# A change to a kernel

A Trainium2 kernel in Tile. Each change is traced through the code before it is run; then its result is given, and at the end why.

## The inputs

From the reference program:

~~~python
D_MODEL = 1024
BATCH = 1
SEQ = 512
DEPTH = 1
GRID_W = 64
CTX_LEN = 256
EPS = 1e-6
MIX_WIDTH = D_MODEL
MLA_HEADS = 8
MLA_NOPE = 64
MLA_ROPE = 32
MLA_V = 64
MLA_Q_RANK = 256
MLA_KV_RANK = 128
MLA_WIDTH = MLA_HEADS * MLA_V
LRU_WIDTH = MIX_WIDTH - MLA_WIDTH
LRU_BLOCKS = 8
LRU_BLOCK = LRU_WIDTH // LRU_BLOCKS
CONV_W = 4
CONV_LEFT = 2
RG_C = 8.0
ROPE_BASE = 10000.0
ROPE_AXIS = MLA_ROPE // 2
ATTN_SCALE = (MLA_NOPE + MLA_ROPE) ** -0.5
Q_BLOCK = 128
COL_Q = 0
COL_KV = COL_Q + MLA_Q_RANK
COL_KR = COL_KV + MLA_KV_RANK
COL_LRU_X = COL_KR + MLA_ROPE
COL_LRU_G = COL_LRU_X + LRU_WIDTH
IN_COLS = COL_LRU_G + LRU_WIDTH
N_EXPERTS = 64
TOP_K = 8
N_GROUPS = 8
TOPK_GROUPS = 4
EXPERT_FF = 256
SHARED_FF = 256
ROUTED_SCALE = 2.5
DISPATCH_BLOCK = 256
kernel_name = "hymba_mla_rglru_moe_dit_layer"
~~~

The reference program's inputs, by name, type and shape:

~~~text
x: float32 [1, 512, 1024]
c: float32 [1, 1024]
ctx: float32 [1, 256, 1024]
c_ctx: float32 [1024]
w_mod: float32 [1, 1024, 6144]
b_mod: float32 [1, 6144]
norm_mix_g: float32 [1, 1024]
w_in: float32 [1, 1024, 1440]
q_norm_g: float32 [1, 256]
w_q_up: float32 [1, 256, 768]
kv_norm_g: float32 [1, 128]
w_kv_up: float32 [1, 128, 1024]
conv_w: float32 [1, 4, 512]
conv_b: float32 [1, 512]
lru_w_a: float32 [1, 2, 8, 64, 64]
lru_b_a: float32 [1, 2, 512]
lru_w_x: float32 [1, 2, 8, 64, 64]
lru_b_x: float32 [1, 2, 512]
lru_lambda: float32 [1, 2, 512]
w_out: float32 [1, 1024, 1024]
norm_ffn_g: float32 [1, 1024]
router_w: float32 [1, 1024, 64]
router_bias: float32 [1, 64]
exp_w_gate: float32 [1, 64, 1024, 256]
exp_w_up: float32 [1, 64, 1024, 256]
exp_w_down: float32 [1, 64, 256, 1024]
sh_w_gate: float32 [1, 1024, 256]
sh_w_up: float32 [1, 1024, 256]
sh_w_down: float32 [1, 256, 1024]
final_norm_g: float32 [1024]
~~~

## The kernel

This version passes the check below. Parts that the changes do not touch are left out, as marked.

~~~python
from contextlib import ExitStack
import concourse.bass as bass
import concourse.tile as tile
from concourse import mybir
from concourse.bass import ds
from concourse.masks import make_identity
F32 = mybir.dt.float32
F32R = mybir.dt.float32r
BF = mybir.dt.bfloat16
I32 = mybir.dt.int32
AF = mybir.ActivationFunctionType
OP = mybir.AluOpType
AX = mybir.AxisListType
PSUM = bass.MemoryType.PSUM
DRAM = bass.MemoryType.DRAM
P = 128
D = 1024
KT = D // P
S = 512
SC = 256
ST = S + SC
NT = S // P
NTA = ST // P
H = 8
NOPE = 64
ROPE = 32
DQK = NOPE + ROPE
QR = 256
KVR = 128
C_KV = QR
C_KR = QR + KVR
C_LX = C_KR + ROPE
LW = 512
C_LG = C_LX + LW
LT = LW // P
E = 64
TOPK = 8
FF = 256
EPS = 1e-6
SCALE = DQK ** -0.5
ROUTED_SCALE = 2.5
CONV_W = 4
GC = (2.0 / 3.141592653589793) ** 0.5
XP = 2 + S + 1 + 2 + SC + 1
UL = XP - 3
UC0 = S + 3
NF = 3
CAPS = ([(128, 128), (128, 64, 32), (128, 64), (128, 32), (128, 29), (128, 20), (128, 13), (128,), (128,), (123,),
         (118,), (113,), (108,), (105,), (64, 32), (64, 32), (64, 31), (64, 29), (64, 27), (64, 26), (64, 24), (64, 23),
         (64, 21), (64, 20), (64, 18), (64, 16), (64, 14), (64, 12), (64, 10), (64, 9)]
        + [(n,) for n in (64, 64, 64, 64, 64, 63, 62, 60, 59, 58, 56, 55, 54, 52, 51, 49, 48, 47, 46, 44, 43, 41, 39,
                          32, 32, 32, 32, 32, 30, 27, 24)] + [(128,)] * NF)
CAPS = [sum(32 if n <= 32 else 64 if n <= 64 else 128 for n in c) for c in CAPS]
NOV = 96
PRI = {
    "fout": 630, "frs": 500, "fsq": 290, "gates_ew": -152, "gates_pe": 133, "lgp": -2, "mod1": 1926,
    "norm1": -105, "norm2": 270, "prep_k": 1088, "prep_q": 812, "qproj": -26, "rope": -235,
    "scan": -1327, "sgu": -27, "small_params": -378, "smul": -125, "split_q": -98, "stage_at": 165,
    "stage_down": 809, "stage_gather": 80, "stage_sel": -470, "stage_trans": 58, "upd": 60, "vproj": 590
}
ENG = {
    "aT": "A", "asq": "D", "fx0": "D", "fx1": "D", "fx2": "P", "fx3": "P", "g0.h": "A", "g0.l": "P",
    "g1.h": "A", "g1.l": "D", "g2.h": "D", "g2.l": "P", "g3.h": "P", "g3.l": "P", "gw.h": "P",
    "gw.l": "P", "h2": "D", "h2T": "A", "hm": "P", "ht0": "D", "ht1": "A", "kr0.h": "P", "kr0.l": "P",
    "kr1.h": "D", "kr1.l": "P", "krh": "A", "krl": "D", "kvn.h": "A", "kvn.l": "D", "l0.h": "A",
    "l0.l": "D", "l1.h": "D", "l1.l": "P", "l2.h": "D", "l2.l": "P", "l3.h": "P", "l3.l": "P",
    "lg1": "P", "lg2": "D", "pk": "A", "pt0": "A", "pt1": "A", "qf": "A", "qn.h": "D", "qn.l": "P",
    "qr": "P", "qr0": "D", "rs": "D", "sT": "A", "sb": "D", "sgT": "A", "sq.h": "A", "sq.l": "D",
    "tb": "D", "u.h": "D", "u.l": "D", "vs": "A", "wk.h": "A", "wk.l": "D", "wkv.h": "P", "wkv.l": "P",
# ... lines 70 to 80 stand in the diff
FAR = 4096
def rope_tables():
    import numpy as np
    n = np.arange(S)
    pos = np.stack([n // 64, n % 64], axis=0).astype(np.float32)
    inv = (np.float32(10000.0) ** (-np.arange(0, 16, 2, dtype=np.float32) / np.float32(16))).astype(np.float32)
    t = np.zeros((64, S), np.float32)
    for a in range(2):
        for half in range(2):
            for j in range(8):
                ang = pos[a] * inv[j]
                r = a * 16 + half * 8 + j
                t[r] = np.cos(ang)
                t[32 + r] = np.sin(ang) * (1.0 if half else -1.0)
    return t
def tile_kernel(tc, x, c, ctx, c_ctx, w_mod, b_mod, norm_mix_g, w_in, q_norm_g, w_q_up, kv_norm_g, w_kv_up,
                conv_w, conv_b, lru_w_a, lru_b_a, lru_w_x, lru_b_x, lru_lambda, w_out, norm_ffn_g,
                router_w, router_bias, exp_w_gate, exp_w_up, exp_w_down, sh_w_gate, sh_w_up, sh_w_down,
                final_norm_g, rope_t, out, caps=None, dbg=None):
    nc = tc.nc
    caps = CAPS if caps is None else caps
    dbg = dbg or {}
    root = ExitStack()
    root.enter_context(tc.manual_schedule(engines={mybir.EngineType.SP}))
    PE, ACT, DVE, POOL, SP = nc.tensor, nc.scalar, nc.vector, nc.gpsimd, nc.sync
    cst = root.enter_context(tc.tile_pool(name="cst", bufs=1))
    dram = root.enter_context(tc.tile_pool(name="dram", bufs=1, space=DRAM))
    h2d = dram.tile([S, D], F32, name="h2d")
    acc = dram.tile([S + P, D], F32, name="acc")
    yd = dram.tile([S * TOPK, D], F32, name="yd")
    def pick(name, default):
        return {"A": ACT, "D": DVE, "P": POOL}[ENG.get(name, default)]
    def cp(name, default, dst, src):
        e = pick(name, default)
        (e.copy if e is ACT else e.tensor_copy)(dst, src)
    def after(ins, other, reason):
        tc.add_manual_dep(ins, other.name, mybir.DependencyInfo(mybir.DependencyClass.Sync, mybir.DependencyReason.DATA),
                          reason=reason)
    def prio(name):
        def deco(f):
            def g(*args, **kw):
                off = PRI.get(name, 0)
                if not off:
                    return f(*args, **kw)
                with tc.high_priority(offset=off):
                    return f(*args, **kw)
            return g
        return deco
    def dump(name, sb, view=None):
        if name in dbg:
            SP.dma_start(dbg[name] if view is None else view(dbg[name]), sb)
    ident = cst.tile([P, P], F32, name="ident")
    make_identity(nc, ident)
    ones = cst.tile([P, P], F32, name="ones")
    DVE.memset(ones, 1.0)
    def rsqrt(pool, dst, src, n, name):
        t = pool.tile([P, n], I32, name=name + "i", bufs=1)
        DVE.tensor_scalar(t, src.bitcast(I32), 1, None, op0=OP.logical_shift_right)
        t2 = pool.tile([P, n], I32, name=name + "j", bufs=1)
        DVE.tensor_scalar(t2, t, -1.0, float(0x5F3759DF), op0=OP.mult, op1=OP.add)
        y = t2.bitcast(F32)
        a = pool.tile([P, n], F32, name=name + "a", bufs=1)
        b = pool.tile([P, n], F32, name=name + "b", bufs=1)
        for it in range(3):
            DVE.tensor_tensor(a, y, y, op=OP.mult)
            DVE.scalar_tensor_tensor(b, a, -0.5, src, op0=OP.mult, op1=OP.mult)
            o = dst
            DVE.scalar_tensor_tensor(o, b, 1.5, y, op0=OP.add, op1=OP.mult)
            y = o
    st_K, st_B, st_A, st_H, st_L, st_P = (ExitStack() for _ in range(6))
    cs2 = st_K.enter_context(tc.tile_pool(name="cs2", bufs=1))
    tab = cs2.tile([P, S], F32, name="tab")
    prow = tab[:, 0:P]
    pcol = cs2.tile([P, 64], F32, name="pcol")
    POOL.memset(prow[0:64], 0.0)
    r0 = 0
    col = {}
    for nm, src, n in (("gmix", norm_mix_g[0].rearrange("(k p) -> k p", p=P), 8),
                       ("qg", q_norm_g[0].rearrange("(k p) -> k p", p=P), 2),
                       ("kvg", kv_norm_g[0].rearrange("(k p) -> k p", p=P), 1),
# ... lines 161 to 184 left out
    DVE.tensor_scalar(cth, cth, 0.5, 0.5, op0=OP.mult, op1=OP.add)
# ... lines 186 to 191 left out
    ps = st_P.enter_context(tc.tile_pool(name="psm", bufs=1, space=PSUM))
    pK = st_K.enter_context(tc.tile_pool(name="pK", bufs=1))
# ... lines 194 to 198 left out
    pB = st_B.enter_context(tc.tile_pool(name="pB", bufs=1))
    pA = st_A.enter_context(tc.tile_pool(name="pA", bufs=1))
    hH = pA.tile([P, KT, ST], F32R, name="hH")
    hL = pA.tile([P, KT, ST], F32R, name="hL")
    pH = st_H.enter_context(tc.tile_pool(name="pH", bufs=1))
# ... lines 204 to 211 left out
    def split(hi, lo, src, name):
        cp(name + ".h", "A", hi, src)
        pick(name + ".l", "D").tensor_tensor(lo, src, hi.bitcast(F32), op=OP.subtract)
# ... lines 215 to 305 left out
    def mm3(p, wt, k, first, last, lat=True, cx=True):
        hv, lv = wt
        for i, (w, m) in enumerate(((hv, hH), (hv, hL), (lv, hH))):
            st, sp = first and i == 0, last and i == 2
# ... lines 310 to 366 left out
    pZ = st_Z.enter_context(tc.tile_pool(name="pZ", bufs=1, side="right"))
    pL = st_L.enter_context(tc.tile_pool(name="pL", bufs=1, side="right"))
# ... lines 369 to 418 left out
    def small_params():
# ... lines 420 to 423 left out
        DVE.tensor_scalar(sm[0], sm[1], 2.0, None, op0=OP.add)
        DVE.reciprocal(sm[2], sm[0])
        DVE.tensor_tensor(sm[0], sm[1], sm[2], op=OP.mult)
        DVE.tensor_tensor(sm[1], sm[0], sm[0], op=OP.mult)
# ... lines 428 to 430 left out
        DVE.scalar_tensor_tensor(sm[2], sm[2], 1.0, sm[0], op0=OP.add, op1=OP.mult)
        DVE.tensor_scalar(sm[3], lam, -1.0, 0.0, op0=OP.mult, op1=OP.max)
        DVE.scalar_tensor_tensor(sm[3], sm[2], 2.0, sm[3], op0=OP.mult, op1=OP.add)
        DVE.tensor_scalar(spp, sm[3], 4.0, None, op0=OP.mult)
# ... lines 435 to 446 left out
    A, B, W = {}, {}, {}
# ... lines 448 to 472 left out
    def gates_ew(i, d, zs):
# ... lines 474 to 483 left out
        DVE.scalar_tensor_tensor(tx, tx, 1.0, us[i], op0=OP.add, op1=OP.mult)
        DVE.scalar_tensor_tensor(w, w, 1.0, ta, op0=OP.add, op1=OP.mult)
        A[i, d], W[i, d], B[i, d] = a, w, tx
# ... lines 487 to 490 left out
    def scan(i, d):
        a, b = A[i, d], B[i, d]
# ... lines 493 to 534 left out
    wg = wtile(C4, 0, "g0")
# ... lines 536 to 559 left out
        DVE.scalar_tensor_tensor(x_, h_, 1.0, x_, op0=OP.add, op1=OP.mult)
# ... lines 561 to 628 left out
    pT = st_T.enter_context(tc.tile_pool(name="pT", bufs=1))
# ... lines 630 to 638 left out
    def vproj(t):
# ... lines 640 to 642 left out
        cp("vs", "A", vsb[:, t].rearrange("p h d -> p (h d)"), p[:, 0:512])
    @prio("prep_kr")
    def prep_kr(i):
        for hh in range(2):
            cp("krh", "A", kHt[i][64:96, hh, :], krF[64:96, :])
            pick("krl", "D").tensor_tensor(kLt[i][64:96, hh, :], krF[64:96, :], kHt[i][64:96, hh, :].bitcast(F32), op=OP.subtract)
    @prio("prep_k")
    def prep_k(i, cx, p):
# ... lines 651 to 654 left out
        for hh in range(2):
            pv_ = p[64 * hh:64 * hh + 64, 0:c1 - c0]
            cp("pk", "A", kh[0:64, hh, c0:c1], pv_)
            DVE.tensor_tensor(kl[0:64, hh, c0:c1], pv_, kh[0:64, hh, c0:c1].bitcast(F32), op=OP.subtract)
    @prio("prep_q")
    def prep_q(i, hh, p, qf, rt, eng):
# ... lines 661 to 664 left out
        cp("qf", "A", qf, p)
        eng.tensor_tensor(rt[64:96, :], qf[64:96, :], tab[64:96, :], op=OP.mult)
        eng.tensor_tensor(qf[64:96, :], qf[96:128, :], tab[96:128, :], op=OP.mult)
        eng.tensor_tensor(qf[64:96, :], qf[64:96, :], rt[64:96, :], op=OP.add)
# ... lines 669 to 702 left out
    ps = st_P.enter_context(tc.tile_pool(name="psa", bufs=1, space=PSUM))
    pT2 = st_T2.enter_context(tc.tile_pool(name="pT2", bufs=1))
# ... lines 705 to 725 left out
        pm = pT2.tile([P, ST], F32, tag="P", name="P", bufs=2)
# ... lines 727 to 729 left out
    def scale(u):
        DVE.reciprocal(SM[u][:, 1:2], SM[u][:, 1:2])
        DVE.tensor_scalar(Pm[u], Pm[u], SM[u][:, 1:2], None, op0=OP.mult)
    @prio("trans")
    def trans(u):
        pt = pT2.tile([P, NTA, P], F32, tag="PT", name="PT", bufs=3)
        for hf in range(2):
# ... lines 737 to 741 left out
            cp(f"pt{hf}", "A", o, p[:, 0:3 * P])
# ... lines 743 to 761 left out
    for n, u in enumerate(units):
# ... lines 763 to 773 left out
        elif n == LT:
# ... lines 775 to 778 left out
            pW0 = root.enter_context(tc.tile_pool(name="pW0", bufs=1, side="right"))
            yH = pW0.tile([P, KT, S], F32R, tag="g0", name="yH")
# ... lines 781 to 801 left out
    pW1 = root.enter_context(tc.tile_pool(name="pW1", bufs=1, side="right"))
# ... lines 803 to 816 left out
    ps = st_X.enter_context(tc.tile_pool(name="pso", bufs=1, space=PSUM))
# ... lines 818 to 823 left out
    pW2 = root.enter_context(tc.tile_pool(name="pW2", bufs=1, side="right"))
    pR = root.enter_context(tc.tile_pool(name="pR", bufs=1))
    pE = root.enter_context(tc.tile_pool(name="pE", bufs=1))
    pO = st_O.enter_context(tc.tile_pool(name="pO", bufs=1))
# ... lines 828 to 830 left out
        return pE.tile([P, n], F32, tag=tag, name=name, bufs=b)
# ... lines 832 to 857 left out
    g2b = pR.tile([P, D], F32, name="g2b")
    brd(g2b, 6)
    jj = pR.tile([P, 8, 8], F32, name="jj")
    POOL.iota(jj, pattern=[[-1, 8], [1, 8]], base=0, channel_multiplier=0, allow_small_or_imprecise_dtypes=True)
    POOL.tensor_scalar(jj, jj, 0.0, None, op0=OP.is_lt)
    jj32 = pR.tile([P, NT, 8, 8], F32, name="jj32")
    POOL.tensor_copy(jj32, jj[:, None].to_broadcast([P, NT, 8, 8]))
    onb = pR.tile([P, P], BF, name="onb")
    POOL.memset(onb, 1.0)
    ltri = pR.tile([P, P], BF, name="ltri")
    POOL.memset(ltri, 1.0)
    POOL.affine_select(out=ltri, in_=ltri, pattern=[[1, P]], compare_op=OP.is_gt, fill=0.0, base=0, channel_multiplier=-1)
    ir = pR.tile([P, P], F32, name="ir")
    POOL.iota(ir, pattern=[[1, P]], base=0, channel_multiplier=0, allow_small_or_imprecise_dtypes=True)
    ic = pR.tile([P, 1], F32, name="ic")
    POOL.iota(ic, pattern=[[0, 1]], base=0, channel_multiplier=1, allow_small_or_imprecise_dtypes=True)
    isf = pR.tile([P, E], F32, name="isf")
    POOL.tensor_scalar(isf, ir[:, 0:E], float(NF), None, op0=OP.is_ge)
    spad = pR.tile([P, 1], F32, name="spad")
    POOL.tensor_scalar(spad, ic, float(S), None, op0=OP.add)
    icf = pR.tile([P, 1], F32, name="icf")
    POOL.tensor_scalar(icf, ic, float(NF), None, op0=OP.is_ge)
    posR = pR.tile([P, NT, E], F32, name="posR")
    V = pR.tile([P, NT, E, 7], BF, name="V")
# ... lines 882 to 909 left out
    DVE.scalar_tensor_tensor(A2, A2, 1.0, gfb, op0=OP.add, op1=OP.mult)
# ... lines 911 to 930 left out
    def tr2(t):
# ... lines 932 to 934 left out
        cp("h2T", "A", h2T[:, :, t * P:(t + 1) * P], p.rearrange("p (k t) -> p k t", k=KT))
# ... lines 936 to 959 left out
    order = ORDER
    GS, DS, NW = (5, 0, 1, 4, 2, 3), (0, 1, 2, 3, 4, 5), 6
# ... lines 962 to 978 left out
    blocks, at = [], 0
    for n, r in enumerate(order):
        if n >= E - LATE:
            assert caps[r] <= P
            at = 0
        for u in range(0, caps[r], 32):
            if at % P == 0:
                b = Blk()
                b.q, b.units, b.dyn, b.late = len(blocks), [], None, False
                blocks.append(b)
            blocks[-1].units.append((n, r, u))
            at += 32
    for b in blocks:
        ns = [u[0] for u in b.units]
        w = 128 if len(set(ns)) == 1 else 64 if len(ns) == 4 and ns[0] == ns[1] and ns[2] == ns[3] else 32
        b.tiles = [(c, min(w, 32 * len(ns) - c)) + b.units[c // 32] for c in range(0, 32 * len(ns), w)]
# ... lines 995 to 1001 left out
    for b in blocks[-LATE:]:
        b.late = True
    loads, seen, last = [], set(), {}
    for b in blocks:
# ... lines 1006 to 1008 left out
        for u in b.units:
            last[u[0]] = b.q
    loads = loads[:2 * NW] + sorted(loads[2 * NW:], key=lambda z: (z[2], z[1] == "d"))
    XS = NX - NW
# ... lines 1013 to 1025 left out
    def load_upto(m):
        while loads:
            n, what, _ = loads[0]
            r = order[n]
            if n > m or r < E - NF and "routed" not in state or n >= NW and last[prev[n]] > state[what]:
                return
            loads.pop(0)
            if n not in eid:
                eid[n] = r - (E - NF) if r >= E - NF else SP.value_load(eids[0:1, r:r + 1], min_val=0, max_val=E - 1)
# ... lines 1035 to 1051 left out
    st_M = ExitStack()
    st_M.enter_context(tc.manual_schedule(engines={mybir.EngineType.PE}))
# ... lines 1054 to 1062 left out
    DVE.tensor_scalar(scr, scr, 0.5, 0.5, op0=OP.mult, op1=OP.add)
# ... lines 1064 to 1071 left out
    DVE.tensor_reduce(m1, selg, axis=AX.X, op=OP.max)
    DVE.tensor_tensor(eq, selg, m1[:, :, None].to_broadcast(G), op=OP.is_equal)
    DVE.scalar_tensor_tensor(se, eq, -1e30, selg, op0=OP.mult, op1=OP.add)
    DVE.tensor_reduce(m2, se, axis=AX.X, op=OP.max)
    DVE.tensor_reduce(cn, eq, axis=AX.X, op=OP.add)
    DVE.tensor_scalar(cn, cn, 1.5, -1e30, op0=OP.is_lt, op1=OP.mult)
    DVE.tensor_tensor(cn, cn, m1, op=OP.add)
    DVE.tensor_tensor(m2, m2, cn, op=OP.max)
    DVE.tensor_tensor(m1, m1, m2, op=OP.add)
# ... lines 1081 to 1086 left out
    DVE.tensor_tensor(gt, gi, go, op=OP.is_gt)
    DVE.tensor_tensor(ge, gi, go, op=OP.is_equal)
    DVE.tensor_tensor(ge, ge, jj32, op=OP.mult)
    DVE.tensor_tensor(gt, gt, ge, op=OP.add)
    DVE.tensor_reduce(cn, eq, axis=AX.X, op=OP.add)
# ... lines 1092 to 1096 left out
        DVE.max(out=m8[:, t, :], in_=sel[:, t, :])
        DVE.match_replace(out=rep[:, t, :], in_to_replace=m8[:, t, :], in_values=sel[:, t, :], imm_value=-3e38)
    ch = pO.tile(T4, BF, name="ch")
    DVE.tensor_tensor(ch, sel, rep, op=OP.not_equal)
# ... lines 1101 to 1107 left out
    key = pO.tile([P, E], F32, name="key")
    kc = pR.tile([P, 4], F32, name="kc")
    DVE.tensor_scalar(key[0:E], pcn[0:E, 0:E], 64.0, 64.0, op0=OP.mult, op1=OP.add)
    DVE.tensor_copy(kc[0:E, 1:2], pcn[0:E, E:E + 1])
    DVE.tensor_tensor(key[0:E], key[0:E], isf[0:E], op=OP.mult)
    DVE.tensor_scalar(kc[0:E, 0:1], kc[0:E, 1:2], 64.0, 64.0, op0=OP.mult, op1=OP.add)
    DVE.tensor_tensor(key[0:E], key[0:E], ir[0:E, 0:E], op=OP.subtract)
    DVE.scalar_tensor_tensor(kc[0:E, 0:1], kc[0:E, 0:1], icf[0:E], ic[0:E], op0=OP.mult, op1=OP.subtract)
    DVE.tensor_scalar(key[0:E], key[0:E], kc[0:E, 0:1], None, op0=OP.is_gt)
    DVE.tensor_reduce(kc[0:E, 2:3], key[0:E], axis=AX.X, op=OP.add)
    perm = pR.tile([P, E], F32, name="perm")
# ... lines 1119 to 1121 left out
    eids = pR.tile([1, E], I32, name="eids")
    DVE.tensor_copy(eids, pe_[0:1, 0:E])
    dump("eids", eids)
    state["routed"] = True
    load_upto(NF)
    ws = se.rearrange("p (t g) j -> p t (g j)", t=NT)
    wsum = pO.tile([P, NT], F32, name="wsum")
    DVE.tensor_tensor(ws, ch, scr, op=OP.mult)
    DVE.tensor_reduce(wsum, ws, axis=AX.X, op=OP.add)
    DVE.reciprocal(wsum, wsum)
    DVE.tensor_scalar(wsum, wsum, ROUTED_SCALE, None, op0=OP.mult)
    DVE.tensor_tensor(ws, ws, wsum[:, :, None].to_broadcast(T4), op=OP.mult)
    ppos = pn("ppos")
    for t in range(NT):
        for t2 in range(t + 1):
            PE.matmul(ppos[:, t * E:(t + 1) * E], ltri if t2 == t else onb, ch[:, t2, :], start=(t2 == 0), stop=(t2 == t))
    pm1 = eq.rearrange("p (t g) j -> p t (g j)", t=NT)
    DVE.scalar_tensor_tensor(pm1.rearrange("p t e -> p (t e)"), ppos[:, 0:NT * E], 1.0,
                             ch.rearrange("p t e -> p (t e)"), op0=OP.add, op1=OP.mult)
    sgu(2, 4, 6)
    sTs = []
    for src in (pm1, ws):
        p = pn("ptr")
        for t in range(NT):
            PE.transpose(p[0:E, t * P:(t + 1) * P], src[:, t, :], ident)
        sTs.append(et("sv", "sT"))
        cp("sT", "A", sTs[-1][0:E, :], p[0:E, :])
    sgu(2, 6, 8)
    def ranked(sT):
        p = pn("ppr")
        for t in range(NT):
            PE.matmul(p[:, t * E:(t + 1) * E], sT[0:E, t * P:(t + 1) * P], perm[0:E], start=True, stop=True)
        return p[:, 0:NT * E].rearrange("p (t e) -> p t e", t=NT)
    def tables(pw_):
        DVE.tensor_scalar(rep, posR, 0.5, None, op0=OP.is_ge)
        cnt = et("sv", "cnt")[:, 0:NT * E]
        for t in range(NT):
            DVE.tensor_tensor_scan(cnt[:, t * E:(t + 1) * E], ones[:, 0:E], rep[:, t, :], 0.0, op0=OP.mult, op1=OP.add)
        DVE.tensor_scalar(V[:, :, :, 3], cnt.rearrange("p (t e) -> p t e", t=NT), -1.0, None, op0=OP.add)
        DVE.tensor_copy(V[:, :, :, 4], pw_)
        DVE.tensor_tensor(rep, pw_, V[:, :, :, 4], op=OP.subtract)
        DVE.tensor_copy(V[:, :, :, 5], rep)
        DVE.tensor_tensor(rep, rep, V[:, :, :, 5], op=OP.subtract)
        DVE.tensor_copy(V[:, :, :, 6], rep)
    pse = None
    @prio("stage_sel")
    def stage_sel(b):
        b.sv = sv = pE.tile([P, NT, P], BF, tag="svb", name="sv", bufs=2)
        if b.rows < P:
            DVE.memset(sv, 0.0)
        for c, w, n, r, u in b.runs:
            col_ = posR[:, :, r] if b.dyn is None else b.dyn[0]
            DVE.tensor_tensor(sv[:, :, c:c + w], iot[:, u:u + w][:, None, :].to_broadcast([P, NT, w]),
                              col_[:, :, None].to_broadcast([P, NT, w]), op=OP.is_equal)
    yw = []
    @prio("stage_gather")
    def stage_gather(b, p=None, c0=0, c1=7):
        if p is None:
            p = pse.tile([P, 512], F32, tag="ix", name="ix", bufs=1)
        for c, w, n, r, u in b.tiles:
            for t in range(NT):
                v = V[:, t, r, c0:c1] if b.dyn is None else b.dyn[1][:, t, :]
                PE.matmul(p[c:c + w, c0:c1], b.sv[:, t, c:c + w], v, start=(t == 0), stop=(t == NT - 1))
        m = b.rows
        if c0 == 0:
            b.tk = tk = pE.tile([P, 1], F32, tag="t1", name="t1", bufs=4)
            b.ix = pE.tile([P, 1], I32, tag="bix", name="bix", bufs=8)
            DVE.tensor_reduce(tk[0:m], p[0:m, 0:3], axis=AX.X, op=OP.add)
            DVE.tensor_scalar(b.ix[0:m], tk[0:m], float(FAR), None, op0=OP.add)
            b.hg = et("hg", "hg")
            POOL.indirect_dma_start(out=b.hg[0:m], out_offset=None, in_=h2d,
                                    in_offset=bass.IndirectOffsetOnAxis(ap=b.ix[0:m, :1], axis=0),
                                    bounds_check=S - 1, oob_is_err=False)
        if c1 == 7:
            b.w = pE.tile([P, 1], F32, tag="bw", name="bw", bufs=8)
            b.iy = pE.tile([P, 1], I32, tag="biy", name="biy", bufs=8)
            if b.late:
                DVE.tensor_scalar(b.iy[0:m], b.tk[0:m], float(FAR), spad[0:m], op0=OP.add, op1=OP.min)
            else:
                t2 = pE.tile([P, 1], F32, tag="t2", name="t2", bufs=2)
                DVE.scalar_tensor_tensor(t2[0:m], b.tk[0:m], float(TOPK), p[0:m, 3:4], op0=OP.mult, op1=OP.add)
# ... lines 1203 to 1209 stand in the diff
    pw_ = ranked(sTs[1])
    ixp = [pn("ix0")]
    stage_gather(blocks[0], ixp[0], 0, 3)
    stage_sel(blocks[1])
    sgu(3, 1, 3)
    smul(2)
    ixp.append(pn("ix1"))
    stage_gather(blocks[1], ixp[1], 0, 3)
    sgu(3, 3, 8)
    tables(pw_)
    smul(3)
    st_O.close()
    st_E2 = ExitStack()
# ... lines 1223 to 1237 stand in the diff
        for i0 in range(0, KT, 4):
            p = pse.tile([P, 512], F32, tag="tr", name="tr", bufs=2)
# ... lines 1240 to 1246 stand in the diff
    def stage_gu(b):
        m = b.rows
        p = pse.tile([P, 512], F32, tag="gu", name="gu", bufs=2)
        for k in range(KT):
            for c, w, n, r, u in b.tiles:
                PE.matmul(p[c:c + w, :], b.hT[:, k, c:c + w], wg[n][:, :, k, :], start=(k == 0), stop=(k == KT - 1))
        b.act = et("act", "act")
        ACT.activation(b.act[0:m], p[0:m, 0:FF], AF.Silu)
        DVE.tensor_tensor(b.act[0:m], b.act[0:m], p[0:m, FF:2 * FF], op=OP.mult)
    @prio("stage_at")
    def stage_at(b):
        m = b.rows
        p = pse.tile([P, 512], F32, tag="at", name="at", bufs=1)
        b.aT = et("aT", "aT")[:, 0:2 * m].rearrange("p (k c) -> p k c", k=2)
        for k in range(2):
            PE.transpose(p[:, k * m:(k + 1) * m], b.act[0:m].rearrange("t (p k) -> t k p", k=2)[:, k, :], ident[0:m, 0:m])
        cp("aT", "A", b.aT, p[:, 0:2 * m].rearrange("p (k c) -> p k c", k=2))
    @prio("stage_down")
    def stage_down(b):
        m = b.rows
        p = pse.tile([P, 1024], F32, tag="dn", name="dn", bufs=1)
        for n0 in range(0, D, 512):
            for k in range(2):
                for c, w, n, r, u in b.tiles:
                    PE.matmul(p[c:c + w, n0:n0 + 512], b.aT[:, k, c:c + w], wd_[n][:, k, n0:n0 + 512],
                              start=(k == 0), stop=(k == 1))
        y = et("y", "y")
        DVE.scalar_tensor_tensor(y[0:m], p[0:m], b.w[0:m], g2b[0:m], op0=OP.mult, op1=OP.mult)
        if b.dyn is not None:
            return y
        if b.late:
            POOL.indirect_dma_start(out=acc, out_offset=bass.IndirectOffsetOnAxis(ap=b.iy[0:m, :1], axis=0),
                                    in_=y[0:m], in_offset=None, bounds_check=S + P - 1, oob_is_err=True, compute_op=OP.add)
            return
        ins = POOL.indirect_dma_start(out=yd, out_offset=bass.IndirectOffsetOnAxis(ap=b.iy[0:m, :1], axis=0),
                                      in_=y[0:m], in_offset=None, bounds_check=S * TOPK - 1, oob_is_err=False).ins
        if yw:
            tc.declare_no_dep(ins, group="yd", reason="every token and choice has a row of its own")
        tc.add_to_no_dep_group("yd", ins)
        yw.append(ins)
    def over_table():
        ccol = pR.tile([P, 8], F32, name="ccol")
        tot = caps
        DVE.memset(ccol, 0.0)
        DVE.tensor_scalar(ccol[0:E, 0:1], ic[0:E], 0.0, float(tot[0]), op0=OP.mult, op1=OP.add)
        for r in range(1, E):
            if tot[r] != tot[r - 1]:
                DVE.tensor_scalar(ccol[0:E, 1:2], ic[0:E], float(r), float(tot[r] - tot[r - 1]), op0=OP.is_ge, op1=OP.mult)
                DVE.tensor_tensor(ccol[0:E, 0:1], ccol[0:E, 0:1], ccol[0:E, 1:2], op=OP.add)
        yield
        pov = pse.tile([P, 512], F32, tag="ix", name="pov", bufs=1)
        PE.matmul(pov[0:E, 0:1], perm[0:E], kc[0:E, 1:2], start=True, stop=True)
        DVE.tensor_tensor(ccol[0:E, 1:2], pov[0:E, 0:1], ccol[0:E, 0:1], op=OP.subtract)
        nb = ccol[0:E, 2:3]
        for j in range(4):
            DVE.tensor_scalar(ccol[0:E, 3:4], ccol[0:E, 1:2], float(j * P), None, op0=OP.is_gt)
            DVE.tensor_tensor(nb, nb, ccol[0:E, 3:4], op=OP.add)
        utri = pR.tile([P, E], F32, name="utri")
        DVE.tensor_scalar(utri[0:E], ir[0:E, 0:E], ic[0:E], None, op0=OP.is_ge)
        yield
        pcu = pse.tile([P, 512], F32, tag="ix", name="pcu", bufs=1)
        PE.matmul(pcu[0:E, 0:1], utri[0:E], nb, start=True, stop=True)
        PE.matmul(pcu[0:1, 1:2], ones[0:E, 0:1], nb, start=True, stop=True)
        cum = ccol[0:E, 4:5]
        DVE.tensor_copy(cum, pcu[0:E, 0:1])
        nov = pR.tile([1, 1], I32, name="nov")
        DVE.tensor_copy(nov, pcu[0:1, 1:2])
        DVE.tensor_tensor(ccol[0:E, 5:6], cum, nb, op=OP.subtract)
        DVE.scalar_tensor_tensor(ccol[0:E, 6:7], ccol[0:E, 5:6], -float(P), ccol[0:E, 0:1], op0=OP.mult, op1=OP.add)
        gA = pR.tile([P, NOV], F32, name="gA")
        gB = pR.tile([P, NOV], F32, name="gB")
        DVE.tensor_scalar(gA[0:E], ir[0:E, 0:NOV], cum, None, op0=OP.is_ge)
        DVE.tensor_scalar(gB[0:E], ir[0:E, 0:NOV], ccol[0:E, 5:6], None, op0=OP.is_ge)
        DVE.tensor_tensor(gB[0:E], gB[0:E], gA[0:E], op=OP.subtract)
        yield
        pot = pse.tile([P, 512], F32, tag="ix", name="pot", bufs=1)
        PE.matmul(pot[0:1, 0:NOV], ones[0:E, 0:1], gA[0:E], start=True, stop=True)
        PE.matmul(pot[:, P:P + NOV], ccol[0:E, 6:7].to_broadcast([E, P]), gB[0:E], start=True, stop=True)
        ovr = pR.tile([1, NOV], I32, name="ovr")
        DVE.tensor_scalar(ovr, pot[0:1, 0:NOV], float(E - 1), None, op0=OP.min)
        obase = pR.tile([P, NOV], F32, name="obase")
        DVE.scalar_tensor_tensor(obase, ir[:, 0:NOV], float(P), pot[:, P:P + NOV], op0=OP.mult, op1=OP.add)
        yield nov, ovr, obase
    NB = len(blocks)
# ... lines 1331 to 1337 stand in the diff
            (t, k), (w, n) = rest.pop(0)
            if w in "sd":
                z = dtile(n, [P, 2, D], "yl")
            else:
                if w == "g":
                    place[n] = gtile(n, [P, 4, D], "yl")
                z = place[n][:, 0:2, :] if w == "g" else place[n][:, 2:4, :]
            ins = SP.dma_start(z, ydv[t, :, k:k + 2, :]).ins
            for y_ in yw:
                after(ins, y_, "rows of all blocks but the last")
            yl[t, k] = z
    def add_pair(t, k):
        x_ = xs[:, t]
        for j in range(2):
            DVE.tensor_tensor(x_, x_, yl[t, k][:, j, :], op=OP.add)
    def shared_load():
        w = dtile(XS, [P, 2, D], "wd_s")
        SP.dma_start(w.rearrange("p k f -> p (k f)"), sh_w_down[0].rearrange("(p k) f -> p (k f)", k=2))
        return w
    def shared_scale():
        for k in range(2):
            DVE.tensor_tensor(wd_s[:, k, :], wd_s[:, k, :], g2b, op=OP.mult)
    def shared_down(t):
        pt = pse.tile([P, 512], F32, tag="at", name="at", bufs=1)
        sT = et("aT", "sgT").rearrange("p (k t) -> p k t", k=2)
        for k in range(2):
            PE.transpose(pt[:, k * P:(k + 1) * P], sga[t].rearrange("t (p k) -> t k p", k=2)[:, k, :], ident)
        cp("sgT", "A", sT, pt[:, 0:FF].rearrange("p (k t) -> p k t", k=2))
        for n0 in range(0, D, 512):
            p = pse.tile([P, 512], F32, tag="gu", name="sd", bufs=2)
# ... lines 1368 to 1377 stand in the diff
        ACT.copy(sgk[:, t], sga[t])
        sga[t] = sgk[:, t]
    table = over_table()
    for i, b in enumerate(blocks):
        if i + 1 < NB:
            stage_gu(blocks[i + 1])
        stage_at(b)
        if i + 2 < NB:
            stage_trans(blocks[i + 2])
        if i == 0:
            stage_gather(blocks[LA - 1])
            stage_sel(blocks[LA])
        if i + LA < NB:
            stage_gather(blocks[i + LA])
        if i + LA + 1 < NB:
            stage_sel(blocks[i + LA + 1])
        stage_down(b)
        state["g"], state["d"] = min(i + 1, NB - 1), i
        load_upto(E - 1)
        j = i - last[XS]
        if j == 0:
            xs = gtile(XS, [P, NT, D], "xs")
            wd_s = shared_load()
        elif j == 3:
            shared_scale()
        elif 4 <= j < 4 + NT:
            shared_down(j - 4)
        if i >= NB - LATE - 1:
            assert not loads and j >= 3 + NT, (i, j, loads, last[XS])
            sum_loads(i)
        if i == NB - 2:
            add_pair(0, 0)
            add_pair(0, 2)
# ... lines 1411 to 1417 stand in the diff
    DVE.memset(rz[:, 0:1], 0.0)
    ACT.activation(rz[:, 1:2], rz[:, 0:1], AF.Sqrt)
    ya = [et("hg", "ya") for _ in range(NT)]
    fgb = et("hT", "fgb")
    SP.dma_start(fgb, final_norm_g[None, :].to_broadcast([P, D]))
    for t in range(NT):
        SP.dma_start(ya[t], acc[t * P:(t + 1) * P, :])
    fs = [None]
    p = pse.tile([P, D], F32, tag="dn", name="fs", bufs=1)
    fs.append([p[:, 0:512], p[:, 512:1024]])
    for t in range(2, NT):
        fs.append([pse.tile([P, 512], F32, tag=("tr", "gu")[t % 2], name="fs", bufs=2) for _ in range(2)])
    for t in range(1, NT):
        for k in range(4):
            for h in range(2):
                PE.matmul(fs[t][h], ident, yl[t, k - k % 2][:, k % 2, h * 512:(h + 1) * 512], start=(k == 0), stop=(k == 3))
    add_pair(0, 4)
    add_pair(0, 6)
    for t in range(1, NT):
        add_pair(t, 4)
        add_pair(t, 6)
        for h in range(2):
            x_ = xs[:, t, h * 512:(h + 1) * 512]
            DVE.tensor_tensor(x_, x_, fs[t][h], op=OP.add)
# ... lines 1442 to 1468 stand in the diff
        b = Blk()
        b.rows, b.q, b.tiles, b.runs, b.late = P, 0, [(0, P, -1, 0, 0)], [(0, P, -1, 0, 0)], True
        wdma.clear()
        wg[-1], wd_[-1] = load_gu(es_, E - 1), load_d(es_, E - 1)
        rv = DVE.value_load(ovr[0:1, ds(iv, 1)], min_val=0, max_val=E - 1)
        oc = pE.tile([P, NT], F32, name="oc")
        ov = pE.tile([P, NT, 7], BF, name="ov")
        DVE.tensor_copy(oc, posR[:, :, ds(rv, 1)].rearrange("p t o -> p (t o)"))
        DVE.tensor_copy(ov, V[:, :, ds(rv, 1), :].rearrange("p t o c -> p t (o c)"))
        ob = pE.tile([P, 1], F32, name="ob")
        DVE.tensor_copy(ob, obase[:, ds(iv, 1)])
        DVE.tensor_scalar(oc, oc, ob, None, op0=OP.subtract)
        b.dyn = (oc, ov)
        stage_sel(b)
        stage_gather(b)
        stage_trans(b)
        stage_gu(b)
        stage_at(b)
        y = stage_down(b)
        idb = pE.tile([P, 256], F32, tag="act", name="idb", bufs=2).bitcast(BF)[:, 0:P]
        DVE.tensor_copy(idb, ident)
        for t in range(NT):
            p = pse.tile([P, 512], F32, tag="at", name="pos", bufs=1)
            PE.matmul(p[:, 0:P], b.sv[:, t, :], idb, start=True, stop=True)
            so = et("aT", "so")[:, 0:P]
            DVE.tensor_copy(so, p[:, 0:P])
            for h in range(2):
                z = pse.tile([P, 512], F32, tag="gu", name="pov2", bufs=2)
                x_ = xs[:, t, h * 512:(h + 1) * 512]
# ... lines 1498 to 1504 stand in the diff
_INS = ['x', 'c', 'ctx', 'c_ctx', 'w_mod', 'b_mod', 'norm_mix_g', 'w_in', 'q_norm_g', 'w_q_up', 'kv_norm_g', 'w_kv_up',
        'conv_w', 'conv_b', 'lru_w_a', 'lru_b_a', 'lru_w_x', 'lru_b_x', 'lru_lambda', 'w_out', 'norm_ffn_g',
        'router_w', 'router_bias', 'exp_w_gate', 'exp_w_up', 'exp_w_down', 'sh_w_gate', 'sh_w_up', 'sh_w_down',
        'final_norm_g']
_OUTS = [((1, S, D), 'float32')]
def kernel(**inputs):
    import numpy as _np
    import concourse.bacc as _bacc
    import concourse.tile as _tile
    from concourse import mybir as _mybir
    from concourse.bass_utils import run_bass_kernel_spmd as _run
    nc = _bacc.Bacc("TRN2", target_bir_lowering=False, num_devices=1)
    arrays, args = {}, []
    for name in _INS + ['rope_t']:
        a = rope_tables() if name == 'rope_t' else _np.ascontiguousarray(inputs[name])
        arrays[f"in_{name}_dram"] = a
        args.append(nc.dram_tensor(f"in_{name}_dram", a.shape, _mybir.dt.from_np(a.dtype), kind="ExternalInput").ap())
    for i, (shape, dtype) in enumerate(_OUTS):
        dt = _mybir.dt.from_np(_np.dtype(dtype))
        args.append(nc.dram_tensor(f"out_{i}_dram", shape, dt, kind="ExternalOutput").ap())
    with _tile.TileContext(nc) as tc:
        tile_kernel(tc, *args)
    r = _run(nc, [arrays], core_ids=[0])
    got = tuple(r.results[0][f"out_{i}_dram"] for i in range(len(_OUTS)))
    return got[0]
~~~

## The check

Each version is built for the chip and then run in the instruction-level simulator with its race detector on. The run must end, and the outputs must be finite and agree with the reference within bounds. A version can fail by a data race, a semaphore race, a deadlock, NaN or inf, wrong values, a read of memory that it has not written, or a refusal by the build. The simulator fills memory that was never written with NaN and refuses most reads of bytes that still belong to an earlier tile. Tile gives a tile its slot at its first write; tiles of one tag take their slots in the order in which the code first writes them, while other ready work may be reordered; a deadlock over slots is found when the kernel is built.

## Change 1, to the kernel above

~~~diff
--- before.py
+++ after.py
@@ -70,11 +70,11 @@
     "wo.h": "A", "wo.l": "D", "wq.h": "A", "wq.l": "D", "wqu.h": "D", "wqu.l": "D", "x1": "D",
     "yat.h": "D", "ylr.h": "A", "ylr.l": "P"
 }
-ORDER = [61, 62, 63, 35, 60, 48, 52, 21, 43, 38, 9, 50, 34, 2, 46, 28,
-         53, 29, 47, 59, 27, 22, 41, 36, 16, 24, 39, 40, 1, 25, 4, 19,
-         20, 26, 15, 5, 58, 31, 49, 30, 3, 51, 6, 18, 17, 42, 23, 37,
-         45, 32, 8, 44, 55, 0, 57, 54, 56, 33, 14, 7, 12, 10, 11, 13]
-LATE = 5
+ORDER = [61, 62, 63, 49, 43, 20, 60, 13, 11, 47, 52, 41, 22, 33, 4, 21,
+         24, 38, 55, 8, 37, 42, 6, 51, 31, 30, 54, 53, 5, 23, 26, 39,
+         56, 2, 15, 1, 18, 14, 36, 29, 3, 25, 34, 45, 0, 17, 7, 50,
+         40, 27, 59, 12, 28, 16, 44, 46, 58, 57, 35, 48, 32, 9, 19, 10]
+LATE = 3
 OUTST = 3
 NX = 52
 L0 = 2
@@ -1203,7 +1203,7 @@
                 DVE.tensor_scalar(b.iy[0:m], t2[0:m], float(FAR * TOPK), None, op0=OP.add)
             DVE.tensor_reduce(b.w[0:m], p[0:m, 4:7], axis=AX.X, op=OP.add)
     LA = 4
-    st_M.enter_context(tc.manual_schedule(engines={mybir.EngineType.DVE}))
+    st_M.enter_context(tc.manual_schedule(engines={mybir.EngineType.DVE, mybir.EngineType.Activation}))
     DVE.tensor_copy(posR, ranked(sTs[0]))
     stage_sel(blocks[0])
     sgu(3, 0, 1)
@@ -1223,15 +1223,13 @@
     pE2 = st_E2.enter_context(tc.tile_pool(name="pE2", bufs=1))
     load_upto(NW - 2)
     sgk = pE2.tile([P, NT, FF], F32, name="sgk")
-    for i in range(2):
-        stage_gather(blocks[i], ixp[i], 3, 7)
     st_X.close()
     st_E = ExitStack()
     pse = st_E.enter_context(tc.tile_pool(name="pse", bufs=1, space=PSUM))
     for tag, n, bufs in (("dn", 1024, 1), ("ix", 512, 1), ("at", 512, 1), ("gu", 512, 2), ("tr", 512, 2)):
         pse.tile([P, n], F32, tag=tag, name=tag, bufs=bufs)
     @prio("stage_trans")
-    def stage_trans(b):
+    def stage_trans(b, eng="D"):
         m = b.rows
         flat = et("hT", "hT")
         b.hT = flat[:, 0:KT * m].rearrange("p (k c) -> p k c", c=m)
@@ -1240,7 +1238,7 @@
             for i in range(4):
                 PE.transpose(p[:, i * m:(i + 1) * m], b.hg[0:m, (i0 + i) * P:(i0 + i + 1) * P], ident[0:m, 0:m])
             if i0:
-                cp("ht1", "D", flat[:, i0 * m:(i0 + 4) * m], p[:, :4 * m])
+                cp("ht1", eng, flat[:, i0 * m:(i0 + 4) * m], p[:, :4 * m])
             else:
                 cp("ht0", "A", flat[:, i0 * m:(i0 + 4) * m], p[:, :4 * m])
     @prio("stage_gu")
@@ -1331,7 +1329,7 @@
     load_upto(NW - 1)
     ydv = yd.rearrange("(t p k) f -> t p k f", p=P, k=TOPK)
     pairs = [(t, k) for t in range(NT) for k in range(0, TOPK, 2)]
-    homes = [("s", XS)] + [(w, n) for n in range(E - 5, E) for w in "dgh"]
+    homes = [("s", XS)] + sorted([(w, n) for n in range(E - 5, E) for w in "dgh"], key=lambda z: (last[z[1]], z[1]))
     yl, rest, place = {}, list(zip(pairs, homes)), {}
     def sum_loads(i):
         while rest and (rest[0][1][0] == "s" or last[rest[0][1][1]] <= i):
@@ -1368,10 +1366,12 @@
             for k in range(2):
                 PE.matmul(p, sT[:, k, :], wd_s[:, k, n0:n0 + 512], start=(k == 0), stop=(k == 1))
             ACT.copy(xs[:, t, n0:n0 + 512], p)
-    stage_trans(blocks[0])
+    stage_trans(blocks[0], "A")
+    stage_trans(blocks[1], "A")
+    for i in range(2):
+        stage_gather(blocks[i], None, 3, 7)
     stage_sel(blocks[2])
     stage_gu(blocks[0])
-    stage_trans(blocks[1])
     stage_gather(blocks[2])
     stage_sel(blocks[3])
     for t in range(NT):
@@ -1411,7 +1411,8 @@
         if i in (10, 12, 14, 16):
             got = next(table)
             nov, ovr, obase = got or (None,) * 3
-    st_M.enter_context(tc.manual_schedule(engines={mybir.EngineType.Activation}))
+        if i == 18:
+            n_ov = nc.values_load(nov[0:1, 0:1], min_val=0, max_val=NOV)
     sf = pR.tile([P, NT], F32, name="sf")
     rf = pR.tile([P, NT], F32, name="rf")
     rz = pR.tile([P, 2], F32, name="rz")
@@ -1442,27 +1443,34 @@
     xo = gtile(E - 5, [P, NT, D], "xo")
     def fsq(t):
         ACT.activation(et("y", "jk"), xs[:, t], AF.Square, accum_out=sf[:, t:t + 1])
-    def fout(t):
-        s_, r_ = sf[:, t:t + 1], rf[:, t:t + 1]
+    def frs(t):
+        s_, r_ = sf[:, t:t + 2], rf[:, t:t + 2]
+        y = pR.tile([P, 2, 2], F32, tag=f"fr{t}", name="fr", bufs=1)
         DVE.tensor_scalar(s_, s_, 1.0 / D, EPS, op0=OP.mult, op1=OP.add)
         if t == 0:
-            DVE.tensor_tensor(s_, s_, rz[:, 1:2], op=OP.max)
-        y = pR.tile([P, 2], F32, tag=f"fr{t}", name="fr", bufs=1)
+            DVE.tensor_scalar(s_, s_, rz[:, 1:2], None, op0=OP.max)
         ACT.activation(r_, s_, AF.Sqrt)
-        DVE.reciprocal(y[:, 0:1], r_)
-        DVE.tensor_tensor(y[:, 1:2], y[:, 0:1], y[:, 0:1], op=OP.mult)
-        DVE.scalar_tensor_tensor(y[:, 1:2], y[:, 1:2], -0.5, s_, op0=OP.mult, op1=OP.mult)
-        DVE.scalar_tensor_tensor(r_, y[:, 1:2], 1.5, y[:, 0:1], op0=OP.add, op1=OP.mult)
-        DVE.scalar_tensor_tensor(xo[:, t], xs[:, t], r_, fgb, op0=OP.mult, op1=OP.mult)
+        DVE.reciprocal(y[:, 0], r_)
+        DVE.tensor_tensor(y[:, 1], y[:, 0], y[:, 0], op=OP.mult)
+        DVE.scalar_tensor_tensor(y[:, 1], y[:, 1], -0.5, s_, op0=OP.mult, op1=OP.mult)
+        DVE.scalar_tensor_tensor(r_, y[:, 1], 1.5, y[:, 0], op0=OP.add, op1=OP.mult)
+    def fout(t):
+        DVE.scalar_tensor_tensor(xo[:, t], xs[:, t], rf[:, t:t + 1], fgb, op0=OP.mult, op1=OP.mult)
         SP.dma_start(out[0, t * P:(t + 1) * P, :], xo[:, t])
-    for t in range(NT):
+    def fadd(t):
         DVE.tensor_tensor(xs[:, t], xs[:, t], ya[t], op=OP.add)
         fsq(t)
-        if t:
-            fout(t - 1)
-    fout(NT - 1)
+    fadd(0)
+    fadd(1)
+    fadd(2)
+    frs(0)
+    fadd(3)
+    fout(0)
+    fout(1)
+    frs(2)
+    fout(2)
+    fout(3)
     st_M.close()
-    n_ov = nc.values_load(nov[0:1, 0:1], min_val=0, max_val=NOV)
     with tc.For_i(0, n_ov, 1) as iv:
         rs_ = SP.value_load(ovr[0:1, ds(iv, 1)], min_val=0, max_val=E - 1)
         es_ = SP.value_load(eids[0:1, ds(rs_, 1)], min_val=0, max_val=E - 1)
@@ -1498,7 +1506,10 @@
                 PE.matmul(z, so, y[:, h * 512:(h + 1) * 512], start=True, stop=True)
                 DVE.tensor_tensor(x_, x_, z, op=OP.add)
             fsq(t)
-            fout(t)
+            if t % 2:
+                frs(t - 1)
+                fout(t - 1)
+                fout(t)
     st_E.close()
     st_E2.close()
     root.close()
~~~

### Trace

1. The diff, in order.
 - `ORDER` is a new list and `LATE` goes 5→3. This touches block packing, `last`, load slots, late flags and the asserts.
 - The `manual_schedule` entered at `LA = 4` gains Activation. The later ACT entry is removed.
 - The gathers of blocks 0 and 1, columns 3:7, move from `ixp` in the old PSUM pool to the `ix` tag of `pse`, after both transposes.
 - `stage_trans` gains `eng`, used as the default for `ht1`.
 - `homes` is sorted by `last`.
 - `stage_trans(blocks[1])` moves before `stage_gu(blocks[0])`. This touches tags `hT` and `tr`.
 - `values_load(nov)` moves to i == 18.
 - `fout` splits into `frs` (two columns) and `fout`. `fadd` is new, and the For_i tail works in pairs.

2. Is `ORDER` still a permutation? The rows hold 0 to 63 once each: 9, 19, 10 stand last, and 61, 62, 63 first. Units of 32 rows come from `CAPS`:
 - Expert 0 has 8, 1 has 7, 2 has 6; 3–6 have 5 each, 7–13 have 4, 14–29 have 3, 30–52 have 2, 53–60 have 1, and 61–63 have 4.
 - The sum is 8+7+6+20+28+48+46+8+12 = 183.
 - Late experts are n = 61, 62, 63 = 9, 19, 10, with 4, 3 and 4 units and caps 128, 96, 128. So `assert caps[r] <= P` holds.
 - The rest is 172 units = 43 full blocks. With the three late blocks NB = 46, and `blocks[-LATE:]` is exactly those three.

 A block shared by three experts falls to w = 32 and starts at 0, 32, 64, 96, the legal array positions.

3. Do the loop asserts hold? `XS = NX - NW` = 46 is expert 7. After it, n = 47..60 holds 2+2+3+1+4+3+3+2+2+1+1+2+2+2 = 30 units, so expert 7 ends at unit 141, block 35.
 - The assert starts at i = NB-LATE-1 = 42, where j = 42-35 = 7 and `3 + NT` = 7. It holds with nothing to spare.
 - `shared_down(3)` runs at j = 7, in the same trip but before `sum_loads(42)`. The `("s", XS)` home therefore overwrites `wd_s` only after its last reader in code order.
 - `not loads` needs `last[prev[n]] <= state`. The construction of `prev` is left out. With five slots remaining after XS, n = 63 would follow n = 58, which ends at unit 167, block 41. State there is g = 43, d = 42, so the test passes.

4. Does the sort of `homes` break `place`? `last` for 59 is block 42, 60 is 42, 61 is 43, 62 is 44 and 63 is 45.
 - Sorting on `(last, n)` is stable, so "d", "g", "h" stay together, and "g" sets `place[n]` before "h" reads it. Here the order equals the old one.
 - Sixteen pairs meet sixteen homes. At i = 42 the homes s, 59 and 60 load; then 61, 62 and 63 at i = 43, 44 and 45. `rest` is empty at the end.
 - `add_pair(0, 0)` and `(0, 2)` at i = 44 use s and d59, both loaded at 42.
 - Block 42 is the last non-late block, and its `stage_down` has appended to `yw` before `sum_loads(42)`. The loads therefore follow every `yd` scatter.

5. Could the moved gathers read something unwritten? `stage_gather(b, None, 3, 7)` writes `p[c:c+w, 3:7]` and reads `p[0:m, 3:4]` and `p[0:m, 4:7]`.
 - Columns 0:3 are skipped because c0 ≠ 0, and `b.tk` and `b.ix` remain from the first call.
 - `t1` has 4 buffers and only two are taken by then.
 - `V` columns 3–6 come from `tables(pw_)`, earlier on DVE.
 - `svb` has 2 buffers: sv0 and sv1 are live until these gathers, and `stage_sel(blocks[2])`, the next writer, comes after them.
 - The single `ix` slot is passed on after each block's DVE reads, which precede the next matmul in code order.

 The wait the order needs is the slot release, and it lies ahead of each reuse.

6. Does transposing both blocks before `stage_gu(blocks[0])` overrun `hT`? Two `hT` tiles must now be live at once, where one sufficed before. The buffer count in `et` is left out. However, `fgb = et("hT", "fgb")` is read by `fout` inside For_i after `stage_trans(b)` there takes another `hT`. Those two live together in the passing kernel, so at least two slots exist. `tr` has two buffers, each freed by its copy, so four uses run through.

7. What does `eng` change? `ENG` holds `"ht1": "A"`, and `pick` uses the default only for missing names. The argument is inert; the copies stay on ACT and DVE, both of which may read PSUM.

8. Can ACT in code order form a cycle? PE, DVE, SP and now ACT all run in code order over this span. A cycle needs a tile whose slot is freed only by a later line.
 - For `hT`, `tr`, `ix` and `svb` the releases come earlier, per steps 5 and 6.
 - The copies `ACT.copy(sgk[:, t], sga[t])` follow `stage_gu(blocks[0])`, and the tag of `sga` is left out. If it shared a tag with the early `act` or `hT` tiles there could be a wait on a later ACT line. No printed line shows that. This stays a residual doubt.

9. Is `nov` ready at i == 18? `over_table` yields at trips 10, 12 and 14 (None) and at 16 (the triple). `nov` is then a tile, written by `DVE.tensor_copy(nov, pcu[0:1, 1:2])` in the trip-14 segment. Trip 18 exists, since NB = 46, and `n_ov` is set once before For_i. Its load waits only on earlier DVE work. The value lives longer in registers, and SP continues its expert loads beside it; no printed line shows a shortage.

10. Is `frs` correct?
 - `frs(0)` reads `sf[:, 0:2]` after `fadd(0)` and `fadd(1)`; `frs(2)` reads `sf[:, 2:4]` after `fadd(2)` and `fadd(3)`.
 - `y` is [P, 2, 2], and `y[:, 0]` and `y[:, 1]` are [P, 2], matching `s_`.
 - `rz[:, 1:2]` becomes a [P, 1] pointer scalar, legal on VectorE per the Trainium skill's VectorE page. It holds sqrt(0) = 0, so the max changes nothing.
 - The result y·(1.5 − 0.5·y²·s) is the old formula. `fout(t)` takes `rf[:, t:t+1]` after its pair.
 - In For_i, t = 1 calls `frs(0)`, `fout(0)`, `fout(1)`, and t = 3 calls `frs(2)`, `fout(2)`, `fout(3)`; every `sf` column is fresh.
 - Tags `fr0` and `fr2` are reused with bufs=1 after their last reader.

 Tile supplies the same-engine waits for each of these statistics.

11. Is `xo` written over live data? Its slot n = 59 held pairs (0, 4) and (0, 6), consumed by `add_pair(0, 4)` and `add_pair(0, 6)` before the first `fout`. The four `jk` tiles have no reader, so their slots pass on ACT in order.

12. Forecast: no fault follows from the printed lines. The riskiest new access is the second live `hT` tile with ACT held to code order; the `fgb` use beside the loop's `hT` closes the slot count. The tight assert of step 3 holds at 7. What remains is a slot cycle through the unprinted `sga` tag, which is possible but unsupported. The change should pass.

Verdict before the run: it passes the check (chance of passing: 80 in 100).

### Result

The version passed the check.

## Why change 1 passed

A near version deadlocked:

~~~text
DeadlockException: Deadlock detected!
Tile sv_3840 (needed by I-3841, InstTensorTensor from kernel.py::1174) is waiting for a slot of tag 'svb' of pool 'pE' (bufs=2); all of that tag's slots are held by sv_3713, sv_3735.
Tile wgu_4022 (needed by I-4023, InstDMACopy from kernel.py::964) is waiting for a slot of tag 'g0' of pool 'pW0' (bufs=1); all of that tag's slots are held by wgu_3483.
If the tiles on a line above must be live at the same time, raise bufs= for their tag or give some of them another tag.
  line 1535, in kernel: with _tile.TileContext(nc) as tc:
~~~

From that version to this one:

~~~diff
--- before.py
+++ after.py
@@ -1369,9 +1369,9 @@
     stage_trans(blocks[0], "A")
     stage_trans(blocks[1], "A")
+    for i in range(2):
+        stage_gather(blocks[i], None, 3, 7)
     stage_sel(blocks[2])
     stage_gu(blocks[0])
     stage_gather(blocks[2])
-    for i in range(2):
-        stage_gather(blocks[i], None, 3, 7)
     stage_sel(blocks[3])
     for t in range(NT):
@@ -1412,4 +1412,6 @@
             got = next(table)
             nov, ovr, obase = got or (None,) * 3
+        if i == 18:
+            n_ov = nc.values_load(nov[0:1, 0:1], min_val=0, max_val=NOV)
     sf = pR.tile([P, NT], F32, name="sf")
     rf = pR.tile([P, NT], F32, name="rf")
@@ -1470,5 +1472,4 @@
     fout(3)
     st_M.close()
-    n_ov = nc.values_load(nov[0:1, 0:1], min_val=0, max_val=NOV)
     with tc.For_i(0, n_ov, 1) as iv:
         rs_ = SP.value_load(ovr[0:1, ds(iv, 1)], min_val=0, max_val=E - 1)
~~~

The riskiest place is the tag `svb`, with `bufs=2`. `stage_sel(blocks[0])` and `stage_sel(blocks[1])` fill both slots, and the change moves their last readers, the column 3:7 gathers, later. The call `stage_gather(blocks[i], None, 3, 7)` still stands before `stage_sel(blocks[2])`. So both tiles get their last PE read before DVE needs a third slot, and PE meets nothing there that waits on it.

The near version moved that loop behind `stage_gather(blocks[2])`. PE is held to code order by `st_M`. Its matmuls for block 2 need `b.sv` of block 2; that tile needs a slot of block 0 or 1; those slots are freed only by PE matmuls queued behind block 2's. The message fits: `sv_3840`, needed by an `InstTensorTensor` (the `OP.is_equal` in `stage_sel`), waits while `sv_3713` and `sv_3735` hold the slots, which are very likely blocks 0 and 1. The `g0` line for `wgu_4022` is likely a consequence: a weight load behind stalled matmuls.

The deciding rule comes from the message and code: with all of the tag's slots held, a new tile waits until one of the held tiles has had its last use, and here PE cannot pass its code order. In the kernel before the change the gathers stood ahead of `st_X.close()`, before block 2. A build deadlock yields no program, so nothing reached a chip.

The trace in hindsight. The forecast was right. Step 5 decided it: it counts two `svb` buffers, keeps sv0 and sv1 live until the moved gathers, and puts `stage_sel(blocks[2])` after them. It does not spell out the PE cycle that the other order makes.

The recount gives 183 units, 43 + 3 = 46 blocks, expert 7 ending in block 35 and j = 7 at i = 42.

Step 3 on `prev` and step 8 on the tag of `sga` rested on left-out lines. The finished build settles that no slot cycle exists there and that the asserts hold. Step 12 names `hT` as the riskiest access; the near run shows `svb` breaking instead.

To carry over. When reads of a two-slot tag move later in a kernel whose PE and DVE keep code order, check for each new tile of that tag that, if both slots are held, the last uses of at least one of the two old tiles still stand, each on its own queue, ahead of the first instruction that needs the new tile.
